# A change to a kernel

A Trainium2 kernel in raw Bass for eight cores. Each change is traced through the code before it is run; then its result is given, and at the end why.

## The inputs

From the reference program:

~~~python
D_MODEL = 2048
BATCH = 4
SEQ = 2048
DEPTH = 2
DEC_BATCH = 128
DEC_SEQ = 1
D_MIX_A = D_MODEL // 2
A_HEADS = 8
A_HEAD_DIM = D_MIX_A // A_HEADS
CHUNK = 128
D_MIX_B = D_MODEL // 2
POOL_WINDOWS = (2, 4, 8, 16)
POOL_GROUPS = 4
POOL_GROUP_DIM = D_MIX_B // POOL_GROUPS
POOL_BUF = 15
D_MIX_C = D_MODEL // 2
CONV_WIDTH = 31
CONV_BUF = CONV_WIDTH - 1
N_BRANCH = 3
N_IN = 2 * D_MIX_A + D_MIX_B + 2 * D_MIX_C + N_BRANCH * D_MODEL
D_FF = ((8 * D_MODEL // 3 + 255) // 256) * 256
LN_EPS = 1e-5
def setup_inputs(seed: int = 0) -> dict:
    key = jax.random.key(seed)
    ks = jax.random.split(key, 26)
    beta = (8.0 * DEPTH) ** -0.25
    def nrm(k, shape, scale):
        return jax.random.normal(k, shape, jnp.float32) * scale
    def gain(k, shape):
        return 1.0 + nrm(k, shape, 0.02)
    L = DEPTH
    return {
        "x_prompt": nrm(ks[0], (BATCH, SEQ, D_MODEL), 1.0),
        "x_sample": nrm(ks[1], (DEC_BATCH, DEC_SEQ, D_MODEL), 1.0),
        "state_pool": nrm(ks[2], (L, DEC_BATCH, POOL_BUF, D_MIX_B), 1.0),
        "state_conv": nrm(ks[3], (L, DEC_BATCH, CONV_BUF, D_MIX_C), 1.0),
        "w_in": nrm(ks[4], (L, D_MODEL, N_IN), D_MODEL ** -0.5),
        "b_in": nrm(ks[5], (L, N_IN), 0.02),
        "a_ln_g": gain(ks[6], (L, D_MIX_A)),
        "a_ln_b": nrm(ks[7], (L, D_MIX_A), 0.02),
        "a_ws": nrm(ks[8], (L, A_HEADS, CHUNK, CHUNK), 0.5 * CHUNK ** -0.5),
        "a_bs": 1.0 + nrm(ks[9], (L, A_HEADS, CHUNK), 0.1),
        "w_a_out": nrm(ks[10], (L, D_MIX_A, D_MODEL), beta * D_MIX_A ** -0.5),
        "b_w_group": nrm(ks[11], (L, POOL_GROUPS, POOL_GROUP_DIM, POOL_GROUP_DIM), POOL_GROUP_DIM ** -0.5),
        "b_scale": 1.0 + nrm(ks[12], (L, D_MIX_B), 0.1),
        "w_b_out": nrm(ks[13], (L, D_MIX_B, D_MODEL), beta * D_MIX_B ** -0.5),
        "c_w_dw": nrm(ks[14], (L, CONV_WIDTH, D_MIX_C), CONV_WIDTH ** -0.5),
        "c_b_dw": nrm(ks[15], (L, D_MIX_C), 0.02),
        "c_ln_g": gain(ks[16], (L, D_MIX_C)),
        "c_ln_b": nrm(ks[17], (L, D_MIX_C), 0.02),
        "w_c_out": nrm(ks[18], (L, D_MIX_C, D_MODEL), beta * D_MIX_C ** -0.5),
        "w_out": nrm(ks[19], (L, D_MODEL, D_MODEL), beta * D_MODEL ** -0.5),
        "ln1_g": gain(ks[20], (L, D_MODEL)),
        "ln1_b": nrm(ks[21], (L, D_MODEL), 0.02),
        "w_ffn_up": nrm(ks[22], (L, D_MODEL, 2 * D_FF), D_MODEL ** -0.5),
        "w_ffn_down": nrm(ks[23], (L, D_FF, D_MODEL), beta * D_FF ** -0.5),
        "ln2_g": gain(ks[24], (L, D_MODEL)),
        "ln2_b": nrm(ks[25], (L, D_MODEL), 0.02),
    }
~~~

## The kernel

This version passes the check below. Parts that the changes do not touch are left out, as marked.

~~~python
import numpy as np
from contextlib import ExitStack
import concourse.bass as bass
import concourse.mybir as mybir
from concourse.bass_utils import run_bass_kernel_spmd
F32 = mybir.dt.float32
BF16 = mybir.dt.bfloat16
AF = mybir.ActivationFunctionType
ALU = mybir.AluOpType
AX = mybir.AxisListType
D = 2048
NIN = 11264
# ... lines 13 to 28 left out
class Signal:
    def __init__(self, nc, stack, name, known):
        self.sem = stack.enter_context(nc.semaphore(name))
        self.name = name
        self.n = 0
        self.after = {}
        self.known = known
    def up(self, *key, by=1):
        self.n += by
        assert key not in self.after, (self.name, key)
        self.after[key] = self.n
        return by
    def at(self, *key):
        if self.known is None:
            return 1
        return self.known["sig", self.name][key]
# ... lines 45 to 48 left out
    def wait_ge(self, sig, value):
        if self.seen.get(sig.name, 0) < value:
            self.seen[sig.name] = value
            self.engine.wait_ge(sig.sem, value)
# ... lines 53 to 65 left out
        before = self.order[i - self.size] if i >= self.size else None
# ... lines 67 to 80 left out
        self.before = {}
# ... lines 82 to 86 left out
    def of(self, *key):
        return self.place[key]
    def give(self, sig, *key):
        assert key in self.place and key not in self.back, key
        self.back[key] = (sig, sig.n)
BB = (((0, 367), (367, 367), (734, 366)), ((0, 357), (357, 357), (714, 356)))
FB = (((0, 357), (357, 357), (714, 356)), ((0, 347), (347, 347), (694, 346)))
QB = (((0, 352), (352, 351), (703, 351)), ((30, 342), (372, 341), (713, 341)))
WIDTH = (1070, 1040)
X_PIECES = BB[0] + ((COL_F, 68),)
THIRDS = ((0, 16), (16, 16), (32, 12))
START_F = ((0, 0), (1, 0), (0, 1), (1, 1), (2, 0), (2, 1), (0, 2), (1, 2), (2, 2))
START_C = (("c", 0, 0), ("c", 1, 0), ("c", 0, 1), ("c", 1, 1), ("b", 0, 0), ("b", 0, 1), ("c", 0, 2), ("c", 1, 2), ("b", 0, 2))
BRANCHES = (1, 2, 0)
HALO_V = 9
def rows_of(l, t):
    return 128 if t < 8 else WIDTH[l] - NP
def v_tiles(l):
    return [(8, COL_S, 16)] + ([(HALO_V, COL_H, 128)] if l == 0 else []) + [(t, t * 128, 128) for t in range(8)]
def panel_loads():
    for l in range(DEPTH):
        for key in (("c", 0), ("c", 1), ("b", 0), ("c", 2), ("c", 3), ("c", 4), ("b", 1), ("c", 5), ("b", 2), ("c", 6),
                    ("c", 7), ("b", 3)):
            yield (l,) + key
        yield from rest_of_layer(l)
def panel_releases():
    for l in range(DEPTH):
        for key in (("c", 0), ("c", 1), ("c", 2), ("b", 0), ("c", 3), ("b", 1), ("c", 4), ("c", 5), ("b", 2), ("c", 6),
                    ("c", 7), ("b", 3)):
            yield (l,) + key
# ... lines 117 to 147 left out
PACKED = packed_panels()
def emit(nc, known):
    def din(name, shape):
        return nc.dram_tensor(name, list(shape), F32, kind="ExternalInput").ap()
    def dout(name, shape):
        return nc.dram_tensor(name, list(shape), F32, kind="ExternalOutput").ap()
# ... lines 154 to 183 left out
    gkeep = [nc.dram_tensor(f"gkeep{i}", [128, 1088], BF16, kind="Internal").ap() for i in range(2)]
    xkeep = nc.dram_tensor("xkeep", [WIDTH[0], D], F32, kind="Internal").ap()
    with ExitStack() as st:
        def sb(name, shape, dt=F32):
            return st.enter_context(nc.sbuf_tensor(name, list(shape), dt))
# ... lines 189 to 205 left out
        stats = [sb(f"stats{i}", [128, 32]) for i in range(10)]
# ... lines 207 to 213 left out
        ps = [st.enter_context(nc.psum_tensor(f"ps{i}", [128, 512], F32)) for i in range(8)]
        psb = [p.bitcast(BF16) for p in ps]
# ... lines 216 to 228 left out
        glu = [part(xf_, i * 2176, [128, 1088], BF16) for i in range(2)]
# ... lines 230 to 232 left out
        shifted = part(xf_, A3, [128, 4, 1082], BF16)
# ... lines 234 to 249 left out
        vbf = part(xf_, A3, [128, 10, 1024], BF16)
# ... lines 251 to 268 left out
        def spread(ap, *dims):
            return bass.AP(ap.tensor, ap.offset, [list(ap.ap[0])] + [list(d) for d in dims])
# ... lines 271 to 282 left out
        xst = [signal(f"x{t}_stored") for t in range(9)]
# ... lines 284 to 288 left out
        full = signal("psum_full")
# ... lines 290 to 298 left out
        vb = signal("vbf_made")
# ... lines 300 to 306 left out
        glx = signal("glu_made")
        dg = signal("taps_made")
        wdl = signal("taps_loaded")
        gst = [signal(f"glu{i}_stored") for i in range(2)]
        shl = [signal(f"glu{i}_shifted") for i in range(2)]
        cv = signal("conv_made")
# ... lines 313 to 344 left out
        def _(pe):
# ... lines 346 to 365 left out
            def matmuls(Wv, K, o0, src, c0, n, *key):
                b = open_bank(*key)
                for k in range(K):
                    ins = pe.matmul(ps[b][:, 0:n], lhsT=Wv[:, k, o0:o0 + 128], rhs=src[:, k, c0:c0 + n],
                                    start=k == 0, stop=k == K - 1)
                ins.then_inc(full.sem, full.up(*key))
            def transposes(l, at, t):
                R = rows_of(0 if at == "in" else l, t)
# ... lines 374 to 397 left out
            def conv_pe(l, ch):
                W.wait_ge(dg, dg.at(l, ch))
                W.wait_ge(shl[ch % 2], shl[ch % 2].at(l, ch, 3))
                for i, (q0, n) in enumerate(QB[l]):
                    b = open_bank("cv", l, ch, i)
                    for m in range(8):
                        for g in range(4):
                            ins = pe.matmul(ps[b][32 * g:32 * g + 32, 0:n], lhsT=tapw[ch % 2][:, g * 8 + m, :],
                                            rhs=shifted[:, g, q0 + 4 * m:q0 + 4 * m + n],
                                            start=m == 0, stop=m == 7, tile_position=(0, 32 * g))
                    ins.then_inc(full.sem, full.up("cv", l, ch, i))
            def pool_mix(l, g):
                W.wait_ge(wgl, wgl.at(l, 3))
                W.wait_ge(pl, pl.at(l, 2 * g + 1))
                for dd in range(2):
                    for i, (c0, n) in enumerate(FB[l]):
                        matmuls(WG[:, 2 * g:2 * g + 2, :], 2, dd * 128, pooled, c0, n, "bm", l, 2 * g + dd, i)
            def branches_cb(l):
# ... lines 416 to 434 left out
                for ch in range(2, 8):
                    for i in range(3):
                        c_block(l, ch, i)
                    if ch % 2:
                        pool_mix(l, ch // 2 - 1)
                    if ch == 7:
                        conv_pe(l, 5)
                    for i in range(3):
                        b_block(l, ch - 1, i)
                    if ch < 7:
                        conv_pe(l, ch - 2)
                conv_pe(l, 6)
# ... lines 447 to 453 stand in the diff
                W.wait_ge(cas, cas.at(l, 7))
                for kind, src in (("sum", csum), ("sumsq", csq)):
                    b = open_bank(kind, l, j)
                    pe.matmul(ps[b][:, 0:n], lhsT=ones32[:, :], rhs=src[:, c0:c0 + n], start=True,
                              stop=True).then_inc(full.sem, full.up(kind, l, j))
            def v_tile(l, at, c0, R):
                for hh in range(2):
                    b = open_bank("v", l, at, hh)
                    pe.matmul(ps[b][0:R, 0:512], lhsT=sel[:, hh, 0:R], rhs=row[:, 0:512], start=True, stop=False)
                    for k in range(16):
                        need_panel(l, "v", hh, k // 8)
                        ins = pe.matmul(ps[b][0:R, 0:512], lhsT=xT[:, k, c0:c0 + R],
                                        rhs=panel(8, 512, l, "v", hh, k // 8)[:, k % 8, :], start=False, stop=k == 15)
                    ins.then_inc(full.sem, full.up("v", l, at, hh))
            def u_panel(l, p):
                need_panel(l, "u", p)
                for cc in range(2):
                    for i, (c0, n) in enumerate(FB[l]):
                        matmuls(panel(16, 256, l, "u", p), 16, cc * 128, xT, c0, n, "u", l, p * 2 + cc, i)
                slots.give(full, l, "u", p)
            def mix(l, h):
                for a in range(2):
                    b = open_bank("mix", l, h, a)
                    bias = spread(row[:, h % 4 * 128:h % 4 * 128 + 128], [0, 4], [1, 128])
                    pe.matmul(ps[b][:, 0:512].rearrange("p (a b) -> p a b", b=128), lhsT=sel[:, 2 + h // 4, :], rhs=bias,
                              start=True, stop=False)
                    for tt in range(4):
                        W.wait_ge(lnd, lnd.at(l, "v", a * 4 + tt))
                        ins = pe.matmul(ps[b][:, tt * 128:tt * 128 + 128], lhsT=vbf[:, a * 4 + tt, h * 128:(h + 1) * 128],
                                        rhs=wmT[:, h, :], start=False, stop=tt == 3)
                    ins.then_inc(full.sem, full.up("mix", l, h, a))
            def mix_tail(l):
                W.wait_ge(vb, vb.at(l, 8))
                W.wait_ge(lnd, lnd.at(l, "v", 7))
                for hh in range(2):
                    b = open_bank("mix_s", l, hh)
                    pe.matmul(ps[b][:, 0:64].rearrange("p (a b) -> p a b", b=16), lhsT=sel[:, 2 + hh, :],
                              rhs=spread(row[:, 0:512], [128, 4], [0, 16]), start=True, stop=False)
                    for h4 in range(4):
                        h = hh * 4 + h4
                        ins = pe.matmul(ps[b][:, h4 * 16:h4 * 16 + 16], lhsT=vbf[0:16, 8, h * 128:(h + 1) * 128],
                                        rhs=wdg[:, h, :], start=False, stop=h4 == 3)
                    ins.then_inc(full.sem, full.up("mix_s", l, hh))
                for hh in range(2 if l == 0 else 0):
                    b = open_bank("mix_h", l, hh)
                    pe.matmul(ps[b][:, 0:120].rearrange("p (a b) -> p a b", b=30), lhsT=sel[:, 2 + hh, :],
                              rhs=spread(row[:, 98:512], [128, 4], [1, 30]), start=True, stop=False)
                    for h4 in range(4):
                        h = hh * 4 + h4
                        ins = pe.matmul(ps[b][:, h4 * 30:h4 * 30 + 30], lhsT=vbf[:, HALO_V, h * 128:(h + 1) * 128],
                                        rhs=wmH[:, h, :], start=False, stop=h4 == 3)
                    ins.then_inc(full.sem, full.up("mix_h", l, hh))
            def rows_out(l, src, n, kind):
                for half in range(2):
                    b = open_bank("rows", l, kind, half)
                    for c4 in range(4):
                        ins = pe.transpose(ps[b][0:n, c4 * 128:(c4 + 1) * 128], src[:, half * 4 + c4, :], ident[:, :])
                    ins.then_inc(full.sem, full.up("rows", l, kind, half))
            def branch_a(l):
                W.wait_ge(sell, sell.at("all"))
                W.wait_ge(mixw, mixw.at(l))
                need_xT(l, "in", 0, NTOK if l == 0 else WIDTH[0])
# ... lines 516 to 521 stand in the diff
                    for kh in range(2):
                        slots.give(full, l, "v", hh, kh)
                u_panel(l, 0)
                u_panel(l, 1)
                mix(l, 0)
                mix(l, 1)
                u_panel(l, 2)
                mix(l, 2)
                mix(l, 3)
                u_panel(l, 3)
                mix(l, 4)
                mix(l, 5)
                W.wait_ge(glx, glx.at(l, 7))
# ... lines 535 to 540 left out
            def merge(l):
                for dp in range(8):
                    for bi in BRANCHES:
                        src = (uT, bmix, cact)[bi]
                        for cc in range(2):
                            for i, (c0, n) in enumerate(FB[l]):
# ... lines 547 to 551 left out
                                elif bi == 1:
# ... lines 553 to 555 left out
                                matmuls(panel(8, 256, l, "br", dp, bi), 8, cc * 128, src, c0, n, "br", l, dp, bi, cc, i)
                        slots.give(full, l, "gate", dp, bi)
                        slots.give(full, l, "br", dp, bi)
            def out_tile(l, db, t):
                R = rows_of(l, t)
                b = open_bank("out", l, db, t)
                for k in range(16):
                    need_panel(l, "out", db, k // 8)
                    ins = pe.matmul(ps[b][0:R, 0:512], lhsT=merged[:, k, t * 128:t * 128 + R],
# ... lines 565 to 569 left out
            def down_tile(l, j, db, t):
                R = rows_of(l, t)
                f0, nf = THIRDS[j]
                b = open_bank("fd", l, j, db, t)
                for k in range(nf):
# ... lines 575 to 577 left out
                    ins = pe.matmul(ps[b][0:R, 0:512], lhsT=hT[:, k, t * 128:t * 128 + R],
# ... lines 579 to 636 left out
        def _(act):
            W = Waiter(act)
            def cast_x(l, at, t):
                order = (at, t) == ("mid", 0) or (at, t) == ("in", 0)
                R = rows_of(0 if at == "in" else l, t)
# ... lines 642 to 644 left out
                elif at == "mid":
# ... lines 646 to 649 left out
            def evict_xT(l, at, t):
                R = rows_of(0 if at == "in" else l, t)
                for half in range(2):
                    W.wait_ge(full, full.at("tr", l, at, t, half))
                    src = psb[banks.of("tr", l, at, t, half)][:, 0:1024].rearrange("p (k c) -> p k c", c=128)[:, :, 0:R]
                    act.copy(out=xT[:, half * 8:half * 8 + 8, t * 128:t * 128 + R],
                             in_=src).then_inc(xTs.sem, xTs.up(l, at, t, half))
                    banks.give(xTs, "tr", l, at, t, half)
            def std(l, at, t):
                R = rows_of(l, t) if at != "v" else 16 if t == 8 else 128
                W.wait_ge(st_, st_.at(l, at, t))
                act.activation(out=stats[t][0:R, 26:27], in_=stats[t][0:R, 25:26], func=AF.Sqrt, bias=epsT[0:R, 0:1],
                               scale=1.0).then_inc(sq_.sem, sq_.up(l, at, t))
            def sigmoid(func, bias, n, *key):
# ... lines 664 to 667 left out
                b = ps[banks.of(*key)][:, 0:n]
# ... lines 669 to 676 left out
            def hb_evict(l, ch, i):
# ... lines 678 to 683 left out
                elif l:
                    for t in (2, 3):
                        W.wait_ge(xst[t], xst[t].at(0))
                b = ps[banks.of("hb", l, ch, i)]
# ... lines 688 to 700 left out
                    ins.then_inc(hb.sem, hb.up(l, ch, i))
                banks.give(hb, "hb", l, ch, i)
            def conv_evict(l, ch):
                bias = PV(l, PV_CBD + ch)
                W.wait_ge(sts, sts.at(l))
                for i, (q0, n) in enumerate(QB[l]):
                    W.wait_ge(full, full.at("cv", l, ch, i))
                    b = ps[banks.of("cv", l, ch, i)]
                    m = 30 if q0 == 0 else 0
                    if m:
                        act.activation(out=conv[:, ch, COL_H:COL_E], in_=b[:, 0:30], func=AF.Identity, bias=bias, scale=1.0)
                    act.activation(out=conv[:, ch, q0 + m - 30:q0 + n - 30], in_=b[:, m:n], func=AF.Identity, bias=bias,
# ... lines 713 to 718 stand in the diff
                    for t in (4, 5, 6):
                        W.wait_ge(xst[t], xst[t].at(0))
                for dd in range(2):
                    ch = 2 * g + dd
                    for i, (c0, n) in enumerate(FB[l]):
                        W.wait_ge(full, full.at("bm", l, ch, i))
                        act.activation(out=bmix[:, ch, c0:c0 + n], in_=ps[banks.of("bm", l, ch, i)][:, 0:n], func=AF.Identity,
                                       scale=PV(l, PV_BSC + ch)).then_inc(bm.sem, bm.up(l, ch, i))
                        banks.give(bm, "bm", l, ch, i)
            def branches_cb(l):
                if l == 0:
                    for what, ch, i in START_C:
                        (c_gate if what == "c" else hb_evict)(l, ch, i)
                else:
# ... lines 733 to 739 left out
                    cast_x(l, "in", 5)
                    evict_xT(l, "in", 5)
                    c_gate(l, 0, 1)
                    cast_x(l, "in", 6)
                    c_gate(l, 1, 1)
                    evict_xT(l, "in", 6)
                    cast_x(l, "in", 7)
                    evict_xT(l, "in", 7)
                    hb_evict(l, 0, 0)
                    cast_x(l, "in", 8)
                    hb_evict(l, 0, 1)
                    evict_xT(l, "in", 8)
# ... lines 752 to 760 stand in the diff
                        conv_evict(l, 5)
                    for i in range(3):
# ... lines 763 to 773 stand in the diff
                    if n >= 2:
                        W.wait_ge(lnd, lnd.at(l, "v", v_tiles(l)[n - 2][0]))
                    if n == 2:
                        W.wait_ge(vb, vb.at(l, 8))
                        W.wait_ge(vstored, vstored.at(l))
                    act.activation(out=vraw[n % 2][0:R, hh * 512:hh * 512 + 512], in_=ps[banks.of("v", l, at, hh)][0:R, 0:512],
                                   func=AF.Gelu).then_inc(vr.sem, vr.up(l, at, hh))
                    banks.give(vr, "v", l, at, hh)
            def conv_square(l, ch):
                W.wait_ge(cv, cv.at(l, ch, 2))
                W.wait_ge(cvs, cvs.at(l, ch))
                if ch >= 2:
                    W.wait_ge(cas, cas.at(l, ch - 1))
                elif l:
                    for t in (7, 8):
                        W.wait_ge(xst[t], xst[t].at(0))
# ... lines 790 to 796 left out
            def conv_silu(l, j):
                c0, n = FB[l][j]
                W.wait_ge(pl, pl.at(l, 7))
                for ch in range(8):
                    W.wait_ge(cn, cn.at(l, j, ch))
                    act.activation(out=cact[:, ch, c0:c0 + n], in_=conv[:, ch, c0:c0 + n], func=AF.Silu, bias=PV(l, PV_CLB + ch),
                                   scale=PV(l, PV_CLG + ch)).then_inc(ca.sem, ca.up(l, j, ch))
            def gelu_u(l, p):
                for cc in range(2):
                    ch = p * 2 + cc
                    for i, (c0, n) in enumerate(FB[l]):
                        W.wait_ge(full, full.at("u", l, ch, i))
                        act.activation(out=uT[:, ch, c0:c0 + n], in_=ps[banks.of("u", l, ch, i)][:, 0:n], func=AF.Gelu,
                                       bias=PV(l, PV_BIN + ch), scale=1.0).then_inc(us.sem, us.up(l, ch, i))
                        banks.give(us, "u", l, ch, i)
            def copy_rows(l, n, i, kind):
                W.wait_ge(ca, ca.at(l, 2, 7))
                for half in range(2):
                    W.wait_ge(full, full.at("rows", l, kind, half))
                    act.copy(out=rowbuf[i][0:n, half * 512:half * 512 + 512],
                             in_=ps[banks.of("rows", l, kind, half)][0:n, 0:512]).then_inc(tev.sem, tev.up(l, kind, half))
                    banks.give(tev, "rows", l, kind, half)
            def branch_a(l):
# ... lines 820 to 836 stand in the diff
                W.wait_ge(cn, cn.at(l, 2, 7))
                for dp in range(8):
                    for bi in BRANCHES:
                        for cc in range(2):
                            for i, (c0, n) in enumerate(FB[l]):
                                sigmoid(AF.Sigmoid, PV(l, PV_BIN + 40 + bi * 16 + dp * 2 + cc), n, "gate", l, dp, bi, cc, i)
            def f_gate(l, f, i):
                sigmoid(AF.Silu, None, FB[l][i][1], "fg", l, f, i)
            def norm_start(l, kind, nl, at):
                std(l, kind, 0)
                std(l, kind, 1)
                cast_x(nl, at, 0)
# ... lines 849 to 898 left out
        def _(dve):
# ... lines 900 to 903 left out
            def ln_stats(l, at, t, R, pieces):
                s = stats[t]
# ... lines 906 to 908 left out
            def ln_mean(l, at, t, R, n):
                s = stats[t]
                dve.bn_aggr(out=s[0:R, 24:26], in_=s[0:R, 0:n * 6]).then_inc(st_.sem, st_.up(l, at, t))
            def ln_scale(l, at, t, R, src, g):
                s = stats[t]
                W.wait_ge(sq_, sq_.at(l, at, t))
                dve.reciprocal(out=s[0:R, 26:27], in_=s[0:R, 26:27]).then_inc(step.sem, step.up(step.n))
                stepped(dve.scalar_tensor_tensor(out=src, in0=src, scalar=s[0:R, 24:25], in1=g, op0=ALU.subtract, op1=ALU.mult))
            def ln_row(l, at, t):
                R = rows_of(l, t)
# ... lines 919 to 923 left out
                dve.scalar_tensor_tensor(out=xs, in0=xs, scalar=stats[t][0:R, 26:27], in1=slotf[slots.of(l, "ln", i + 1)][0:R, 0:D],
# ... lines 925 to 928 left out
            def evict_x(l, at, t, db, first, sig, *key):
                R = rows_of(l, t)
                W.wait_ge(full, full.at(*key))
                xs = x[0:R, t, db * 512:(db + 1) * 512]
                p = ps[banks.of(*key)][0:R, 0:512]
# ... lines 934 to 939 left out
            def x_stats(l, at, t, dbs, sig):
                R = rows_of(l, t)
# ... lines 942 to 958 left out
            def states(l):
# ... lines 960 to 962 left out
                if l:
                    for t in (3, 4):
                        W.wait_ge(xst[t], xst[t].at(0))
# ... lines 966 to 980 left out
            def glu_block(l, ch, i):
                c0, n = BB[l][i]
                g = gsig[(gs.at("cg", l, ch, i) - 1) % 3]
                G = glu[ch % 2]
# ... lines 985 to 987 left out
                if ch >= 2:
                    W.wait_ge(gst[ch % 2], gst[ch % 2].at(l, ch - 2))
                elif l:
                    W.wait_ge(xst[0], xst[0].at(0))
                p = ps[banks.of("cval", l, ch, i)]
# ... lines 993 to 1006 left out
                if i == 2:
                    lo = 0 if l == 0 else 30
                    W.wait_ge(gx, gx.n)
                    dve.tensor_scalar(out=G[:, lo:60], in0=G[:, lo:60], scalar1=mask[:, 0:1], scalar2=None,
                                      op0=ALU.mult).then_inc(glx.sem, glx.up(l, ch))
            def conv_sample(l, ch):
                W.wait_ge(sts, sts.at(l))
                W.wait_ge(glx, glx.at(l, ch))
                dve.scalar_tensor_tensor(out=conv[:, ch, COL_S:COL_H], in0=gtail[:, ch, 30:46], scalar=PV(l, PV_WDW + ch * 31 + 30),
                                         in1=convS[:, ch, :], op0=ALU.mult, op1=ALU.add).then_inc(cvs.sem, cvs.up(l, ch))
            def taps(l, ch):
                W.wait_ge(wdl, wdl.at(l))
                if ch >= 2:
                    W.wait_ge(full, full.at("cv", l, ch - 2, 2))
# ... lines 1021 to 1023 left out
            def pad_glu(l):
                if l:
                    W.wait_ge(xst[0], xst[0].at(0))
                for i in range(2):
                    ins = dve.memset(glu[i][:, 1084:1088], 0.0)
                stepped(ins)
            def pool_windows(l, ch):
                B = hbx[ch % 2]
                g = ch // 2
                w = POOL_W[g]
                lo = 0 if l == 0 else 30
                W.wait_ge(hb, hb.at(l, ch))
                if ch >= 2:
                    W.wait_ge(full, full.at("bm", l, 2 * g - 1, 2))
                elif l:
                    for t in (1, 2, 4):
                        W.wait_ge(xst[t], xst[t].at(0))
                stepped(dve.tensor_scalar(out=B[:, lo:45], in0=B[:, lo:45], scalar1=mask[:, 0:1], scalar2=None, op0=ALU.mult))
                cur = B
                off = lo
                for sh, dst in [(1, ptA), (2, ptB), (4, ptA), (8, ptB)][:g + 1]:
                    no = off + sh
                    stepped(dve.tensor_tensor(out=dst[:, no:1069], in0=cur[:, no:1069], in1=cur[:, off:1069 - sh], op=ALU.add))
                    cur = dst
                    off = no
                P = pooled[:, ch % 2, :]
                if l == 0:
                    dve.scalar_tensor_tensor(out=P[:, COL_H:COL_E], in0=cur[:, 15:45], scalar=1.0 / w, in1=B[:, 15:45],
                                             op0=ALU.mult, op1=ALU.subtract)
                dve.scalar_tensor_tensor(out=P[:, 16:NP], in0=cur[:, 61:1069], scalar=1.0 / w, in1=B[:, 61:1069],
                                         op0=ALU.mult, op1=ALU.subtract)
                stepped(dve.tensor_tensor(out=cur[:, 45:61], in0=cur[:, 45:61], in1=invc[:, g * 16:g * 16 + 16], op=ALU.mult))
                dve.tensor_tensor(out=P[:, 0:16], in0=cur[:, 45:61], in1=B[:, 45:61], op=ALU.subtract)
                W.wait_ge(sts, sts.at(l))
                hnew = hbtail[:, ch, 15:31]
                stepped(dve.tensor_tensor(out=poolS[:, ch, :], in0=poolS[:, ch, :], in1=hnew, op=ALU.add))
                dve.scalar_tensor_tensor(out=P[:, COL_S:COL_H], in0=poolS[:, ch, :], scalar=1.0 / w, in1=hnew, op0=ALU.mult,
                                         op1=ALU.subtract).then_inc(pl.sem, pl.up(l, ch))
                W.wait_ge(pl, pl.n)
            def branches_cb(l):
# ... lines 1064 to 1079 left out
                    glu_block(l, 1, 2)
                states(l)
                mix_weights(l)
                conv_sample(l, 0)
                conv_sample(l, 1)
                for ch in range(2, 8):
                    taps(l, ch - 2)
                    pool_windows(l, ch - 2)
                    for i in range(3):
                        glu_block(l, ch, i)
                    conv_sample(l, ch)
                    if ch >= 3:
                        conv_sums(l, ch - 3)
# ... lines 1093 to 1101 stand in the diff
                    W.wait_ge(vr, vr.at(l, at, hh))
                    ins = ln_stats(l, "v", at, R, [(hh, vraw[n % 2][0:R, hh * 512:hh * 512 + 512])])
                stepped(ins)
                ln_mean(l, "v", at, R, 2)
            def v_norm(l, n, at, R):
                src = vraw[n % 2][0:R, :]
                W.wait_ge(vgl, vgl.at(l))
                ln_scale(l, "v", at, R, src, vgb[0:R, 0, :])
                ins = dve.scalar_tensor_tensor(out=src if at == 8 else vbf[0:R, at, :], in0=src, scalar=stats[at][0:R, 26:27],
                                               in1=vgb[0:R, 1, :], op0=ALU.mult, op1=ALU.add)
                ins.then_inc(lnd.sem, lnd.up(l, "v", at))
                if at == 8:
                    W.wait_ge(lnd, lnd.n)
                    dve.tensor_copy(out=vbf[0:R, 8, :], in_=src).then_inc(vb.sem, vb.up(l, 8))
            def conv_sums(l, ch):
                N = WIDTH[l]
                W.wait_ge(sqs, sqs.at(l, ch))
                W.wait_ge(cas, cas.n)
                if ch == 1:
                    if l:
                        for t in (7, 8):
                            W.wait_ge(xst[t], xst[t].at(0))
                    dve.tensor_tensor(out=csum[:, 0:N], in0=conv[:, 0, 0:N], in1=conv[:, 1, 0:N], op=ALU.add)
                elif ch > 1:
                    dve.tensor_tensor(out=csum[:, 0:N], in0=csum[:, 0:N], in1=conv[:, ch, 0:N], op=ALU.add)
                if ch:
                    dve.tensor_tensor(out=csq[:, 0:N], in0=csq[:, 0:N], in1=sqbuf[:, 0:N],
                                      op=ALU.add).then_inc(cas.sem, cas.up(l, ch))
            def conv_mean(l, j):
# ... lines 1131 to 1133 left out
                stepped(dve.tensor_scalar(out=mb, in0=ps[banks.of("sum", l, j)][:, 0:n], scalar1=1.0 / 1024,
# ... lines 1135 to 1138 left out
                dve.scalar_tensor_tensor(out=rb, in0=ps[banks.of("sumsq", l, j)][:, 0:n], scalar=1.0 / 1024,
                                         in1=rb, op0=ALU.mult, op1=ALU.subtract).then_inc(var.sem, var.up(l, j))
                banks.give(var, "sumsq", l, j)
            def conv_norm(l, j):
                c0, n = FB[l][j]
                mb, rb = meanb[j][:, 0:n], rstdb[j][:, 0:n]
                for ch in range(8):
                    c = conv[:, ch, c0:c0 + n]
                    ins = dve.tensor_tensor(out=c, in0=c, in1=mb, op=ALU.subtract)
                    ins.then_inc(step.sem, step.up("c", l, j, ch))
                W.wait_ge(cstd, cstd.at(l, j))
                stepped(dve.reciprocal(out=rb, in_=rb))
                for ch in range(8):
                    c = conv[:, ch, c0:c0 + n]
                    dve.tensor_tensor(out=c, in0=c, in1=rb, op=ALU.mult).then_inc(cn.sem, cn.up(l, j, ch))
                W.wait_ge(cn, cn.n)
            def mix_evict(l, h):
                for i in range(3):
                    W.wait_ge(us, us.at(l, h, i))
                for a in range(2):
                    W.wait_ge(full, full.at("mix", l, h, a))
                    dst = uT[:, h, a * 512:a * 512 + 512]
                    dve.tensor_tensor(out=dst, in0=ps[banks.of("mix", l, h, a)][:, 0:512], in1=dst,
                                      op=ALU.mult).then_inc(mx.sem, mx.up(l, h, a))
                    banks.give(mx, "mix", l, h, a)
            def mix_tail(l):
                for kind, c0, n in (("mix_s", COL_S, 16), ("mix_h", COL_H, 30))[:2 - l]:
                    for hh in range(2):
                        W.wait_ge(full, full.at(kind, l, hh))
                        dst = uT[:, hh * 4:hh * 4 + 4, c0:c0 + n]
                        src = ps[banks.of(kind, l, hh)][:, 0:4 * n].rearrange("p (h c) -> p h c", c=n)
                        dve.tensor_tensor(out=dst, in0=src, in1=dst, op=ALU.mult).then_inc(mx.sem, mx.up(l, kind, hh))
                        banks.give(mx, kind, l, hh)
            def branch_a(l):
                vt = v_tiles(l)
                if l:
                    for t in (6, 7, 8):
                        W.wait_ge(xst[t], xst[t].at(0))
                for n, (at, c0, R) in enumerate(vt):
# ... lines 1178 to 1189 stand in the diff
            def merge(l):
                for dp in range(8):
                    for bi in BRANCHES:
                        for cc in range(2):
                            for i, (c0, n) in enumerate(FB[l]):
                                key = (l, dp, bi, cc, i)
                                g = gsig[(gs.at("gate", *key) - 1) % 3][:, 0:n]
                                W.wait_ge(gs, gs.at("gate", *key))
                                W.wait_ge(full, full.at("br", *key))
                                p = ps[banks.of("br", *key)][:, 0:n]
                                ma = macc[:, cc, c0:c0 + n]
                                if bi == 1:
# ... lines 1202 to 1228 left out
            def f_mult(l, f, i):
# ... lines 1230 to 1234 left out
                dve.tensor_tensor(out=hT[:, f - f0, c0:c0 + n], in0=ps[banks.of("fu", l, f, i)][:, 0:n], in1=g,
# ... lines 1236 to 1287 left out
        def _(pool):
# ... lines 1289 to 1301 left out
            def xT_piece(i):
                c0, n = X_PIECES[i]
                pool.dma_start(out=xT[:, :, c0:c0 + n], in_=xpc[i].rearrange("p (k n) -> p k n", n=n)).then_inc(xTl[i].sem, xTl[i].up("all", by=16))
            for key in panel_loads():
# ... lines 1306 to 1315 left out
                if key == (0, "b", 0):
                    xT_piece(3)
                    pool.dma_start(out=sel[:, :, :], in_=seld).then_inc(sell.sem, sell.up("all", by=16))
                if key == (1, "fd", 2, 0, 1):
                    W.wait_ge(full, full.at("fu", 1, 43, 2))
                    for n in range(6):
                        src = wpk[1, PACKED["fd", 2, 1 + n // 2, n % 2]][:, 0:3072]
                        pool.dma_start(out=ends[:, n * 3072:n * 3072 + 3072], in_=src).then_inc(endl[n].sem, endl[n].up("all", by=16))
                if key[1:] == ("c", 3):
                    if key[0]:
                        W.wait_ge(full, full.at("tr", 1, "in", 8, 1))
                    for g in range(4):
                        pool.dma_start(out=WG[:, 2 * g:2 * g + 2, :], in_=b_wg[key[0], g].rearrange("(c p) d -> p c d", p=128)
                                       ).then_inc(wgl.sem, wgl.up(key[0], g, by=16))
        @block.sync
        def _(sp):
            W = Waiter(sp)
            def mix_consts(l):
                if l:
                    W.wait_ge(xb, xb.at(l, "in", 5))
                    for t in (4, 5):
                        W.wait_ge(xst[t], xst[t].at(0))
                sp.dma_start(out=awf, in_=awsT[l].rearrange("p (h i) -> p h i", i=128)).then_inc(lc.sem, lc.up(l, 0, by=16))
                sp.dma_start(out=caus, in_=causd).then_inc(lc.sem, lc.up(l, 1, by=16))
                sp.dma_start(out=awH, in_=awsHd[l].rearrange("p (h i) -> p h i", i=30)).then_inc(lc.sem, lc.up(l, 2, by=16))
                sp.dma_start(out=causH, in_=causHd).then_inc(lc.sem, lc.up(l, 3, by=16))
                sp.dma_start(out=w00, in_=aw00[l].partition_broadcast(128)).then_inc(lc.sem, lc.up(l, 4, by=16))
                sp.dma_start(out=rst, in_=rowst[l]).then_inc(lc.sem, lc.up(l, 5, by=16))
            def load_states(l):
                if l:
                    W.wait_ge(xf, xf.at("fd", 0, 2, 3, 8))
                sp.dma_start(out=spool, in_=st_poolT[l].rearrange("p c b k -> p (c b k)")).then_inc(sld.sem, sld.up(l, 0, by=16))
                sp.dma_start(out=sconv, in_=st_convT[l].rearrange("p c b k -> p (c b k)")).then_inc(sld.sem, sld.up(l, 1, by=16))
            def store_rows(l):
                for half in range(2):
                    cols = slice(half * 512, half * 512 + 512)
                    W.wait_ge(tev, tev.at(l, "c", half))
                    sp.dma_start(out=o_conv_p[l][:, cols], in_=rowbuf[0][0:30, cols]).then_inc(rows.sem, rows.up(l, "cp", half, by=16))
                    sp.dma_start(out=o_conv_s[l][:, 29, cols], in_=rowbuf[0][30:46, cols]
                                 ).then_inc(rows.sem, rows.up(l, "cn", half, by=16))
                for half in range(2):
                    cols = slice(half * 512, half * 512 + 512)
                    W.wait_ge(tev, tev.at(l, "b", half))
# ... lines 1359 to 1381 stand in the diff
            sp.dma_start(out=mask[:], in_=maskd).then_inc(cst.sem, cst.up(2, by=16))
            sp.dma_start(out=invc[:], in_=invcd).then_inc(cst.sem, cst.up("all", by=16))
            for l in range(DEPTH):
                if l:
                    W.wait_ge(xst[1], xst[1].at(0))
                sp.dma_start(out=wdw4, in_=wdw4d[l]).then_inc(wdl.sem, wdl.up(l, by=16))
                if l == 0:
# ... lines 1389 to 1396 stand in the diff
                sp.dma_start(out=o_conv_s[l][:, 0:29, :], in_=st_conv[l][:, 1:30, :]).then_inc(moved.sem, moved.up("conv", l, by=16))
                W.wait_ge(lnd, lnd.at(l, "v", 8))
                sp.dma_start(out=o_v_s[l], in_=vraw[0][0:16, :]).then_inc(vstored.sem, vstored.up(l, by=16))
                store_rows(l)
                W.wait_ge(gx, gx.at("br", l, 7, 0, 1, 2))
                for t in range(9):
                    R = rows_of(l, t)
                    src = xkeep if l else xin
                    if l:
                        W.wait_ge(xst[t], xst[t].at(0))
                    sp.dma_start(out=x[0:R, t, :], in_=src[t * 128:t * 128 + R, :]).then_inc(xld[t].sem, xld[t].up(l, by=16))
                for t in range(9):
                    R = rows_of(l, t)
                    W.wait_ge(lnd, lnd.at(l, "ln2", t))
                    dst = xkeep[t * 128:t * 128 + R, :] if l == 0 else ys if t == 8 else yp[t * 128:t * 128 + 128, :]
                    sp.dma_start(out=dst, in_=x[0:R, t, :]).then_inc(xst[t].sem, xst[t].up(l, by=16))
            for t in range(9):
                W.wait_ge(xst[t], xst[t].at(1))
# ... lines 1415 to 1421 left out
def build_program():
    known = None
    for _ in range(2):
        nc = bass.Bass("TRN2", target_bir_lowering=False)
# ... lines 1426 to 1428 left out
def _prep_inputs(inp):
# ... lines 1430 to 1432 left out
    sp = f(inp["state_pool"])
# ... lines 1434 to 1478 left out
    for l in range(L):
        for key, i in PACKED.items():
# ... lines 1481 to 1483 left out
            elif kind == "f":
                p = [lay(w_up[l], 0, D, at[0] * 128, 128), lay(w_up[l], 0, D, DFF + at[0] * 128, 128)]
            elif kind == "b":
                p = [lay(w_in[l], 0, D, 2048 + at[0] * 256, 256)]
            elif kind == "v":
                p = [lay(w_in[l], at[1] * 1024, 1024, 1024 + at[0] * 512, 512)]
            elif kind == "u":
                p = [lay(w_in[l], 0, D, at[0] * 256, 256)]
            elif kind == "gate":
                p = [lay(w_in[l], 0, D, 5120 + at[1] * 2048 + at[0] * 256, 256)]
            elif kind == "br":
                p = [lay(w_br[at[1]][l], 0, 1024, at[0] * 256, 256)]
            elif kind == "out":
# ... lines 1497 to 1504 left out
    for c in range(NCORES):
# ... lines 1506 to 1511 left out
        stp = sp[:, c * 16:(c + 1) * 16].reshape(L, 16, 15, 8, 128).transpose(0, 4, 3, 1, 2)
# ... lines 1513 to 1515 left out
        for gq, w in enumerate(POOL_W):
            for tt in range(16):
                cntv = float(w) if half == 1 else float(min(tt + 1, w))
                invc[:, gq * 16 + tt] = 1.0 / cntv
# ... lines 1520 to 1522 left out
        m.update({"xin": xin, "mask": mask, "invc": invc,
                  "st_poolT": np.ascontiguousarray(stp), "st_convT": np.ascontiguousarray(stc),
                  "st_pool": np.ascontiguousarray(sp[:, c * 16:(c + 1) * 16]),
# ... lines 1526 to 1528 left out
def kernel(**inputs):
# ... lines 1530 to 1534 left out
    R = res.results
# ... lines 1536 to 1554 left out
~~~

## The check

Each version is built for the chip and then run in the instruction-level simulator with its race detector on. The run must end, and the outputs must be finite and agree with the reference within bounds. A version can fail by a data race, a semaphore race, a deadlock, NaN or inf, wrong values, a read of memory that it has not written, or a refusal by the build. The simulator fills memory that was never written with NaN and refuses most reads of bytes that still belong to an earlier tile.

## Change 1, to the kernel above

~~~diff
--- before.py
+++ after.py
@@ -447,7 +447,6 @@
                 for i in range(3):
                     b_block(l, 7, i)
                 conv_pe(l, 7)
-                pool_mix(l, 3)
             def conv_stats(l, j):
                 c0, n = FB[l][j]
                 W.wait_ge(consts, consts.at("eps"))
@@ -516,6 +515,8 @@
                 for i, (at, c0, R) in enumerate(v_tiles(l)):
                     v_tile(l, at, c0, R)
                     if i == 0:
+                        pool_mix(l, 3)
+                    if i == 2:
                         for j in range(3):
                             conv_stats(l, j)
                 for hh in range(2):
@@ -713,6 +714,26 @@
                                    scale=1.0).then_inc(cv.sem, cv.up(l, ch, i))
                     banks.give(cv, "cv", l, ch, i)
                 conv_square(l, ch)
+            def keep_glu(l, ch):
+                i = ch % 2
+                lo = 30 * l
+                W.wait_ge(glx, glx.at(l, ch))
+                if ch >= 2:
+                    W.wait_ge(shl[i], shl[i].at(l, ch - 2, 3))
+                elif l:
+                    W.wait_ge(shl[i], shl[i].at(0, 6 + i, 3))
+                act.dma_start(out=gkeep[i][:, lo:1088], in_=glu[i][:, lo:1088]).then_inc(gst[i].sem, gst[i].up(l, ch, by=16))
+            def shift_glu(l, ch):
+                i = ch % 2
+                W.wait_ge(gst[i], gst[i].at(l, ch))
+                if ch:
+                    W.wait_ge(full, full.at("cv", l, ch - 1, 2))
+                elif l:
+                    for t in (6, 7, 8):
+                        W.wait_ge(xst[t], xst[t].at(0))
+                for s in range(4):
+                    src = bass.AP(gkeep[i].tensor, gkeep[i].offset + s, [[1088, 32], [32 * 1088, 4], [1, 1082]])
+                    act.dma_start(out=shifted[32 * s:32 * s + 32, :, :], in_=src).then_inc(shl[i].sem, shl[i].up(l, ch, s, by=16))
             def pool_mix_evict(l, g):
                 W.wait_ge(mixw, mixw.at(l))
                 if l:
@@ -752,9 +773,13 @@
                     c_gate(l, 0, 2)
                     c_gate(l, 1, 2)
                     hb_evict(l, 0, 2)
+                keep_glu(l, 0)
+                keep_glu(l, 1)
                 for ch in range(2, 8):
                     for i in range(3):
                         c_gate(l, ch, i)
+                    if ch == 2:
+                        shift_glu(l, 0)
                     if ch % 2:
                         pool_mix_evict(l, ch // 2 - 1)
                     if ch == 7:
@@ -763,11 +788,13 @@
                         hb_evict(l, ch - 1, i)
                     if ch < 7:
                         conv_evict(l, ch - 2)
+                    shift_glu(l, ch - 1)
+                    keep_glu(l, ch)
                 conv_evict(l, 6)
+                shift_glu(l, 7)
                 for i in range(3):
                     hb_evict(l, 7, i)
                 conv_evict(l, 7)
-                pool_mix_evict(l, 3)
             def gelu_v(l, n, at, R):
                 for hh in range(2):
                     W.wait_ge(full, full.at("v", l, at, hh))
@@ -820,17 +847,19 @@
                 vt = v_tiles(l)
                 for n, (at, c0, R) in enumerate(vt):
                     gelu_v(l, n, at, R)
+                    if n == 0:
+                        pool_mix_evict(l, 3)
                     if n:
                         std(l, "v", vt[n - 1][0])
-                    if n == 1:
+                    if n == 3:
                         for j in range(3):
                             conv_std(l, j)
-                    if n in (4, 6, 8):
-                        conv_silu(l, n // 2 - 2)
                 std(l, "v", 7)
                 W.wait_ge(lnd, lnd.at(l, "v", 7))
                 for p in range(4):
                     gelu_u(l, p)
+                    if p < 3:
+                        conv_silu(l, p)
                 copy_rows(l, 46, 0, "c")
                 copy_rows(l, 31, 1, "b")
             def merge(l):
@@ -1093,9 +1122,9 @@
                 taps(l, 6)
                 taps(l, 7)
                 pool_windows(l, 6)
+                pool_windows(l, 7)
                 conv_sums(l, 5)
                 conv_sums(l, 6)
-                pool_windows(l, 7)
                 conv_sums(l, 7)
             def v_stats(l, n, at, R):
                 for hh in range(2):
@@ -1178,12 +1207,12 @@
                     v_stats(l, n, at, R)
                     if n:
                         v_norm(l, n - 1, vt[n - 1][0], vt[n - 1][2])
-                    if n == 0:
+                    if n == 2:
                         for j in range(3):
                             conv_mean(l, j)
-                    if n in (3, 5, 7):
-                        conv_norm(l, n // 2 - 1)
                 v_norm(l, len(vt) - 1, 7, 128)
+                for j in range(3):
+                    conv_norm(l, j)
                 for h in range(8):
                     mix_evict(l, h)
                 mix_tail(l)
@@ -1359,23 +1388,6 @@
                     sp.dma_start(out=o_pool_p[l][:, cols], in_=rowbuf[1][0:15, cols]).then_inc(rows.sem, rows.up(l, "pp", half, by=16))
                     sp.dma_start(out=o_pool_s[l][:, 14, cols], in_=rowbuf[1][15:31, cols]
                                  ).then_inc(rows.sem, rows.up(l, "all" if half else "pn", by=16))
-            def shift_glu(l, ch):
-                i = ch % 2
-                W.wait_ge(glx, glx.at(l, ch))
-                if ch >= 2:
-                    W.wait_ge(shl[i], shl[i].at(l, ch - 2, 3))
-                elif l:
-                    W.wait_ge(shl[i], shl[i].n)
-                    for t in (6, 7, 8):
-                        W.wait_ge(xst[t], xst[t].at(0))
-                lo = 30 * l
-                sp.dma_start(out=gkeep[i][:, lo:1088], in_=glu[i][:, lo:1088]).then_inc(gst[i].sem, gst[i].up(l, ch, by=16))
-                W.wait_ge(gst[i], gst[i].at(l, ch))
-                if ch:
-                    W.wait_ge(full, full.at("cv", l, ch - 1, 2))
-                for s in range(4):
-                    src = bass.AP(gkeep[i].tensor, gkeep[i].offset + s, [[1088, 32], [32 * 1088, 4], [1, 1082]])
-                    sp.dma_start(out=shifted[32 * s:32 * s + 32, :, :], in_=src).then_inc(shl[i].sem, shl[i].up(l, ch, s, by=16))
             sp.dma_start(out=ident4[:], in_=ident4d).then_inc(cst.sem, cst.up("id4", by=16))
             sp.dma_start(out=pv[:], in_=pvec.rearrange("l p n -> p l n")).then_inc(cst.sem, cst.up(0, by=16))
             sp.dma_start(out=ident[:], in_=identd).then_inc(cst.sem, cst.up(1, by=16))
@@ -1389,8 +1401,6 @@
                     W.wait_ge(xTl[2], xTl[2].at("all"))
                 load_states(l)
                 mix_consts(l)
-                for ch in range(8):
-                    shift_glu(l, ch)
                 W.wait_ge(full, full.at("bm", l, 7, 2))
                 sp.dma_start(out=vgb, in_=rowv[l].partition_broadcast(128)).then_inc(vgl.sem, vgl.up(l, by=16))
                 sp.dma_start(out=o_pool_s[l][:, 0:14, :], in_=st_pool[l][:, 1:15, :]).then_inc(moved.sem, moved.up("pool", l, by=16))
~~~

### Trace

1. The diff, hunk by hunk.
 - PE `branches_cb`: drops `pool_mix(l, 3)` after `conv_pe(l, 7)`.
 - PE `branch_a`: `pool_mix(l, 3)` goes after v tile 0. `conv_stats` (reads `csum`, `csq`; signal `full`) goes from after tile 0 to after tile 2.
 - ACT: new `keep_glu` and `shift_glu` (`glu`, `gkeep`, `shifted`; signals `gst`, `shl`) issue DMAs from the ACT queue.
 - ACT `branches_cb`: calls to both are woven in, and `pool_mix_evict(l, 3)` is removed from the end.
 - ACT `branch_a`: `pool_mix_evict(l, 3)` goes after `gelu_v` 0, `conv_std` to n=3, and `conv_silu` among the `gelu_u` calls.
 - DVE `branches_cb`: `pool_windows(l, 7)` goes ahead of `conv_sums(l, 5)` and `conv_sums(l, 6)`.
 - DVE `branch_a`: `conv_mean` goes from n=0 to n=2, and `conv_norm` to after the last `v_norm`.
 - SP: `shift_glu` and its loop are removed.

2. Are the new DMAs legal? They are issued as `act.dma_start`, bf16 to bf16, with no cast and no transpose. The Trainium skill's DMA page allows plain copies from ACT as HWDGE. The source `[[1088, 32], [32 * 1088, 4], [1, 1082]]` starts at offset s ≤ 3. Its last element is 31·1088 + 3·32·1088 + 1081 + 3 = 139260, below 128·1088 = 139264. It is in bounds, and it is a DRAM-side pattern. Operands close.

3. Does the ACT queue order glu storage and shifting?
 - `keep_glu(l, 0)` and `keep_glu(l, 1)` wait `glx`. `shift_glu(l, 0)` at ch=2 waits `gst[0]`.
 - At the end of ch=2, `shift_glu(l, 1)` waits `full` at `("cv", l, 0, 2)`. PE reaches `conv_pe(l, 0)` at its ch=2, which needs `shl[0]` from the shift already issued. `keep_glu(l, 2)` then waits `shl[0]` at (l, 0, 3), also issued.
 - At ch=5, `shift_glu(l, 4)` waits cv 3, which PE runs in that trip.
 - At ch=7, `shift_glu(l, 6)` waits cv 5, which PE issues before `b_block(l, 6, i)`. After the loop, `shift_glu(l, 7)` waits cv 6.
 - No cycle arises from these waits alone. The gkeep rewrite waits for the earlier shifts of that parity, so DRAM order holds too. For l=1, `keep_glu` has the waits `shl[i].at(0, 6 + i, 3)`, which cover the last layer-0 readers.

4. Does the DVE loop keep pace with ACT inside ch=2..7? In trip ch, DVE runs `conv_sums(l, ch - 3)`. ACT in trips 2..6 runs `conv_evict(l, ch - 2)`, whose `conv_square(l, ch - 2)` waits `cas.at(l, ch - 3)` from trip 4 on.
 - At ch=4, ACT `conv_square(l, 2)` waits cas 1, and DVE trip 4 ends with `conv_sums(l, 1)`. Before that, DVE needs `hb` 2, from ACT's trip 3, and `gs` for block 4, from `c_gate` at the start of ACT's trip 4. Both are earlier than the wait.
 - At ch=7, `conv_evict(l, 5)` waits cas 4, produced by DVE's trip 7. That trip first needs `hb` 5, from ACT trip 6, and `c_gate` 7, which precedes `conv_evict(l, 5)`. This closes.

5. After the loops, does the new DVE order still meet ACT? DVE's order is now `taps(l, 6)`, `taps(l, 7)`, `pool_windows(l, 6)`, `pool_windows(l, 7)`, `conv_sums(l, 5)`, `conv_sums(l, 6)`, `conv_sums(l, 7)`.
 - `taps(l, 6)` waits cv 4 and `taps(l, 7)` waits cv 5, both from PE. `pool_windows(l, 6)` waits `hb` 6, which ACT's trip 7 gives.
 - `pool_windows(l, 7)` executes `W.wait_ge(hb, hb.at(l, ch))` with ch=7. That value needs the `hb_evict(l, 7, i)` calls.
 - ACT's order after its loop is `conv_evict(l, 6)`, `shift_glu(l, 7)`, then `hb_evict(l, 7, i)`. `conv_evict(l, 6)` ends with `conv_square(l, ch)` for ch=6.
 - `conv_square` holds `if ch >= 2:` and `W.wait_ge(cas, cas.at(l, ch - 1))`, so ACT waits `cas.at(l, 5)`.
 - The increment `cas.up(l, ch)` for ch=5 sits in `conv_sums(l, 5)`. The DVE loop covers only 0..4, so number 5 is the call after `pool_windows(l, 7)`.

6. Can anything break that circle? ACT at `cas` 5 holds back `hb_evict(l, 7, 0..2)`. DVE at `hb` 7 holds back `conv_sums(l, 5)`. `cas` rises only once per ch from 1 to 7, so in layer 0 its value is 4 while the wait asks for 5. The Waiter's cache skips only values already awaited, and none as high was. `hb` for channel 7 has no other producer in the printed code; the lines inside `hb_evict` are left out, but all of it follows `conv_evict(l, 6)` in ACT's stream. In the old order `conv_sums(l, 5)` and `conv_sums(l, 6)` came before `pool_windows(l, 7)`, so cas 5 arrived first. The circle stands in layer 0 on every schedule.

7. Remaining: moving `conv_stats`. DVE now runs `v_norm` 0 and 1 before `conv_mean`. `v_norm` writes `vbf[0:R, 8, :]`, and `vbf` begins at A3, as `shifted` does. `csum` and `csq` wait for x tiles 7 and 8, and `vbf` for 6, 7, 8, which suggests overlap. PE's `conv_stats` after tile 2 has no printed wait on or from these writes. The addresses of `csum` and `csq` are left out, so a race is suspected but unproved. It also lies beyond the point reached in step 6.

8. Remaining: the late pool mix. PE uses 2 banks for v tile 0 and 6 for `pool_mix(l, 3)`, and ACT evicts in that same order. SP's wait on `("bm", l, 7, 2)` before `vgb` comes before `v_norm` 0 waits `vgl`. No further cycle here. Whether `vraw` shares bytes with pool buffers depends on omitted lines.

9. Weighing: the certain fault is met first, in layer 0 before branch A. ACT in `conv_square(l, 6)` waits for `conv_sums(l, 5)`, while DVE in `pool_windows(l, 7)` waits for `hb_evict(l, 7, ·)`. The possible `vbf` and `csum` race comes later and rests on unseen addresses. The forecast is a hang.

Verdict before the run: it deadlocks (chance of passing: 2 in 100).

### Result

The version deadlocked.

~~~text
DeadlockException: Deadlock detected!
simulate(): machine quiescent with 5 timeline(s) still parked — deadlock:
  Core 0: ACT waits for DVE, DVE waits for ACT.
  Core 0: ACT is stuck at I-28231 (EventSemaphore, just before kernel.py:817): conv_summed (Sem170) is 4 and must be >= 5. DVE I-31236 (TensorTensor, kernel.py:1157) would add 1, but comes 23 instructions after I-31213, where DVE is stuck; 9 more instructions would add to it.
  Core 0: DVE is stuck at I-31213 (EventSemaphore, just before kernel.py:1070): hbx_made (Sem154) is 21 and must be >= 24. ACT I-28240 (Activation, kernel.py:690) would add 1, but comes 9 instructions after I-28231, where ACT is stuck; 26 more instructions would add to it.
  Core 0: SP is stuck at I-36109 (EventSemaphore, just before kernel.py:1405): psum_full (Sem141) is 111 and must be >= 122. PE I-2077 (Matmult, kernel.py:405) would add 1, but comes 33 instructions after I-2044, where PE is stuck; 1718 more instructions would add to it.
  Core 0: PE is stuck at I-2044 (EventSemaphore, just before kernel.py:405): glu1_shifted (Sem165) is 192 and must be >= 256. ACT I-28234 (DMACopy, kernel.py:736) would add 16, but comes 3 instructions after I-28231, where ACT is stuck; 19 more instructions would add to it.
  Core 0: PL is stuck at I-35623 (EventSemaphore, just before kernel.py:1339): psum_full (Sem141) is 111 and must be >= 146. PE I-2077 (Matmult, kernel.py:405) would add 1, but comes 33 instructions after I-2044, where PE is stuck; 1718 more instructions would add to it.
~~~

## Trying a fix

Step 5 found it: ACT holds at conv_summed 4 of 5, DVE at hbx_made 21 of 24. conv_sums(l, 5) must precede pool_windows(l, 7); conv_sums(l, 6) may follow. Step 7's likely overlap of vbf with csum or csq is closed by waiting for "sumsq" before v_norm.

~~~diff
--- before.py
+++ after.py
@@ -1123,6 +1123,6 @@
                 taps(l, 7)
                 pool_windows(l, 6)
+                conv_sums(l, 5)
                 pool_windows(l, 7)
-                conv_sums(l, 5)
                 conv_sums(l, 6)
                 conv_sums(l, 7)
@@ -1206,4 +1206,6 @@
                 for n, (at, c0, R) in enumerate(vt):
                     v_stats(l, n, at, R)
+                    if n == 1:
+                        W.wait_ge(full, full.at("sumsq", l, 2))
                     if n:
                         v_norm(l, n - 1, vt[n - 1][0], vt[n - 1][2])
~~~

conv_sums(l, 5) needs only the square from ACT's trip 7, so cas 5 arrives and hb 7 follows; conv_square(l, 7) then gets cas 6. The new wait closes no circle: PE's first three v tiles and conv_stats need only banks that ACT frees before it waits for lnd. The main risk is hidden overlap: conv, meanb and rstdb now live beside more vbf tiles and uT, and vraw beside pool buffers. Chance of passing: 62 in 100.

The patched version passed the check.

The passing run confirms that the order of the two DVE calls clears the deadlock; the patched version was not run on a chip. The wait on "sumsq" rests on left-out addresses: step 7 left the overlap unproved, no run tested the wait alone, and it may be more order than needed. It gives up `v_norm` of tile 8 ahead of `conv_stats`, and `conv_sums(l, 5)` no longer follows `pool_windows(l, 7)`.

## Why change 1 failed

Each engine issues its own stream in order, and a semaphore wait stops it; the code and the message bear this out. Before the change, DVE reached `pool_windows(l, 7)` with nothing left behind it that ACT needed before `hb_evict(l, 7, i)`. A chip would hang too (not run): the Trainium skill's hang page names an unsatisfiable set of semaphore waits as a usual cause.

The trace in hindsight. The forecast of a hang was right, and steps 5 and 6 decided it. Step 7's doubt stays open: the failing version stopped before it got there, and the patched version passed with the new wait in place. Whether it would pass without that wait was not run.

To carry over. When calls are reordered on one in-order engine, pair each moved wait with its producer's place in the other engine's stream, and check which of the producer's earlier waits need what the move has postponed.
